# A change to a kernel

A Trainium2 kernel in Tile. Each change is traced through the code before it is run; then its result is given, and at the end why.

## The reference

~~~python
import math
import jax, jax.numpy as jnp
from jax import lax
import numpy as np
D_MODEL = 1024
BATCH = 1
SEQ = 2048
DEPTH = 1
D_CONV = D_MODEL
CONV_K = 3
D_SSM = D_MODEL
SSM_HEAD_DIM = 64
SSM_HEADS = D_SSM // SSM_HEAD_DIM
SSM_GROUPS = 2
HEADS_PER_GROUP = SSM_HEADS // SSM_GROUPS
D_STATE = 128
SSM_CONV_K = 4
CHUNK = 128
SSM_CONV_DIM = D_SSM + 2 * SSM_GROUPS * D_STATE
D_MIX = D_CONV + D_SSM
IN_COLS = 3 * D_CONV + D_SSM + SSM_CONV_DIM + SSM_HEADS
D_FF = 4 * D_MODEL
EPS = 1e-6
kernel_name = "hybrid_shortconv_ssd_parallel_groups"
def _rmsnorm(x, g):
    xf = x.astype(jnp.float32)
    y = xf * lax.rsqrt(jnp.mean(xf * xf, axis=-1, keepdims=True) + EPS)
    return (y * g.astype(jnp.float32)).astype(x.dtype)
def _causal_depthwise_conv(u, w):
    k, ch = w.shape
    return lax.conv_general_dilated(
        u, w[:, None, :].astype(u.dtype), window_strides=(1,), padding=[(k - 1, 0)],
        dimension_numbers=("NWC", "WIO", "NWC"), feature_group_count=ch)
def _ssd_chunked(x, dt, a, b, c):
    bsz, t = x.shape[:2]
    nc = t // CHUNK
    g, e, p, n = SSM_GROUPS, HEADS_PER_GROUP, SSM_HEAD_DIM, D_STATE
    xdt = (x * dt[..., None]).reshape(bsz, nc, CHUNK, g, e, p)
    adt = (dt * a).reshape(bsz, nc, CHUNK, g, e).transpose(0, 1, 3, 4, 2)
    bc = b.reshape(bsz, nc, CHUNK, g, n)
    cc = c.reshape(bsz, nc, CHUNK, g, n)
    cs = jnp.cumsum(adt, axis=-1)
    mask = jnp.tril(jnp.ones((CHUNK, CHUNK), dtype=bool))
    seg = jnp.where(mask, cs[..., :, None] - cs[..., None, :], -jnp.inf)
    decay_ls = jnp.exp(seg)
    scores = jnp.einsum("bclgn,bcsgn->bcgls", cc, bc)
    m = scores[:, :, :, None] * decay_ls
    y_diag = jnp.einsum("bcgels,bcsgep->bclgep", m, xdt)
    decay_to_end = jnp.exp(cs[..., -1:] - cs)
    states = jnp.einsum("bclgn,bcgel,bclgep->bcgepn", bc, decay_to_end, xdt)
    chunk_decay = jnp.exp(cs[..., -1])
    def step(carry, inp):
        s_c, d_c = inp
        return carry * d_c[..., None, None] + s_c, carry
    init = jnp.zeros((bsz, g, e, p, n), jnp.float32)
    _, prev = lax.scan(step, init, (jnp.moveaxis(states, 1, 0), jnp.moveaxis(chunk_decay, 1, 0)))
    prev = jnp.moveaxis(prev, 0, 1)
    y_off = jnp.einsum("bclgn,bcgepn,bcgel->bclgep", cc, prev, jnp.exp(cs))
    return (y_diag + y_off).reshape(bsz, t, SSM_HEADS, p)
def setup_inputs(seed: int = 0) -> dict:
    key = jax.random.key(seed)
    ks = jax.random.split(key, 20)
    f32 = jnp.float32
    nrm = lambda k, s, scale: jax.random.normal(k, s, f32) * scale
    gain = lambda k, s: 1.0 + 0.02 * jax.random.normal(k, s, f32)
    x = jax.random.normal(ks[0], (BATCH, SEQ, D_MODEL), f32)
    dt_min, dt_max = 1e-3, 1e-1
    u = jax.random.uniform(ks[6], (DEPTH, SSM_HEADS), f32)
    dt0 = jnp.exp(u * (math.log(dt_max) - math.log(dt_min)) + math.log(dt_min))
    dt_bias = dt0 + jnp.log(-jnp.expm1(-dt0))
    a_log = jnp.log(jax.random.uniform(ks[7], (DEPTH, SSM_HEADS), f32, 1.0, 16.0))
    return {
        "x": x,
        "norm_mix_pre": gain(ks[1], (DEPTH, D_MODEL)),
        "w_in": nrm(ks[2], (DEPTH, D_MODEL, IN_COLS), D_MODEL ** -0.5),
        "conv_a_w": nrm(ks[3], (DEPTH, CONV_K, D_CONV), CONV_K ** -0.5),
        "ssm_conv_w": nrm(ks[4], (DEPTH, SSM_CONV_K, SSM_CONV_DIM), SSM_CONV_K ** -0.5),
        "ssm_conv_b": nrm(ks[5], (DEPTH, SSM_CONV_DIM), 0.02),
        "dt_bias": dt_bias,
        "a_log": a_log,
        "d_skip": gain(ks[8], (DEPTH, SSM_HEADS)),
        "conv_out_norm": gain(ks[9], (DEPTH, D_CONV)),
        "ssm_out_norm": gain(ks[10], (DEPTH, D_SSM)),
        "w_out": nrm(ks[11], (DEPTH, D_MIX, D_MODEL), D_MIX ** -0.5),
        "norm_mix_post": gain(ks[12], (DEPTH, D_MODEL)),
        "norm_mlp_pre": gain(ks[13], (DEPTH, D_MODEL)),
        "w_up": nrm(ks[14], (DEPTH, D_MODEL, D_FF), D_MODEL ** -0.5),
        "w_down": nrm(ks[15], (DEPTH, D_FF, D_MODEL), D_FF ** -0.5),
        "norm_mlp_post": gain(ks[16], (DEPTH, D_MODEL)),
    }
def reference(x, norm_mix_pre, w_in, conv_a_w, ssm_conv_w, ssm_conv_b, dt_bias, a_log, d_skip,
              conv_out_norm, ssm_out_norm, w_out, norm_mix_post, norm_mlp_pre, w_up, w_down,
              norm_mlp_post):
    bsz, t, _ = x.shape
    split_at = [D_CONV, 2 * D_CONV, 3 * D_CONV, 3 * D_CONV + D_SSM,
                3 * D_CONV + D_SSM + SSM_CONV_DIM]
    for i in range(DEPTH):
        h = _rmsnorm(x, norm_mix_pre[i])
        proj = jnp.einsum("btd,de->bte", h, w_in[i])
        x_a, c_a, b_a, z, xbc, dt_raw = jnp.split(proj, split_at, axis=-1)
        y_a = b_a * _causal_depthwise_conv(c_a * x_a, conv_a_w[i])
        y_a = _rmsnorm(y_a, conv_out_norm[i])
        xbc = _causal_depthwise_conv(xbc, ssm_conv_w[i]) + ssm_conv_b[i].astype(xbc.dtype)
        xbc = jax.nn.silu(xbc)
        xs, bs, cs_ = jnp.split(xbc, [D_SSM, D_SSM + SSM_GROUPS * D_STATE], axis=-1)
        xs = xs.reshape(bsz, t, SSM_HEADS, SSM_HEAD_DIM).astype(jnp.float32)
        bs = bs.reshape(bsz, t, SSM_GROUPS, D_STATE).astype(jnp.float32)
        cs_ = cs_.reshape(bsz, t, SSM_GROUPS, D_STATE).astype(jnp.float32)
        dt = jax.nn.softplus(dt_raw.astype(jnp.float32) + dt_bias[i].astype(jnp.float32))
        a = -jnp.exp(a_log[i].astype(jnp.float32))
        y_s = _ssd_chunked(xs, dt, a, bs, cs_) + d_skip[i].astype(jnp.float32)[:, None] * xs
        y_s = y_s.reshape(bsz, t, D_SSM) * jax.nn.silu(z.astype(jnp.float32))
        y_s = _rmsnorm(y_s.reshape(bsz, t, SSM_GROUPS, D_SSM // SSM_GROUPS),
                       ssm_out_norm[i].reshape(SSM_GROUPS, D_SSM // SSM_GROUPS))
        y_s = y_s.reshape(bsz, t, D_SSM).astype(x.dtype)
        mix = jnp.einsum("bte,ed->btd", jnp.concatenate([y_a, y_s], axis=-1), w_out[i])
        x = x + _rmsnorm(mix, norm_mix_post[i])
        h = _rmsnorm(x, norm_mlp_pre[i])
        f = jnp.square(jax.nn.relu(jnp.einsum("btd,df->btf", h, w_up[i])))
        f = jnp.einsum("btf,fd->btd", f, w_down[i])
        x = x + _rmsnorm(f, norm_mlp_post[i])
    return x
_first_inputs = setup_inputs
def setup_inputs(seed=0):
    import zlib
    import numpy as np
    out = dict(_first_inputs(seed))
    spreads = {}
    factors = {'ssm_conv_b': 3.595,
     'd_skip': 8.0,
     'conv_out_norm': 5.491,
     'ssm_out_norm': 5.501,
     'norm_mix_post': 3.878,
     'norm_mlp_pre': 4.113,
     'norm_mlp_post': 4.954}
    for name, (base, spread) in spreads.items():
        noise = np.random.default_rng([zlib.crc32(name.encode()), seed]).standard_normal(out[name].shape)
        drawn = base * np.exp(spread * noise) if base else spread * noise
        out[name] = __import__('jax').numpy.asarray(drawn.astype(out[name].dtype))
    for name, factor in factors.items():
        out[name] = (out[name] * factor).astype(out[name].dtype)
    return out
_narrow_inputs = setup_inputs
def setup_inputs(seed=0):
    out = dict(_narrow_inputs(seed))
    wider = {'d_skip': 5.22,
     'conv_out_norm': 4.34,
     'ssm_out_norm': 4.44,
     'norm_mix_post': 3.07,
     'norm_mlp_pre': 3.43,
     'norm_mlp_post': 4.14}
    for name, times in wider.items():
        mean = out[name].mean()
        out[name] = (mean + times * (out[name] - mean)).astype(out[name].dtype)
    return out
_drawn_inputs = setup_inputs
def setup_inputs(seed=0):
    import zlib
    import numpy as np
    out = dict(_drawn_inputs(seed))
    spreads = {}
    factors = {}
    for name, (base, spread) in spreads.items():
        noise = np.random.default_rng([zlib.crc32(name.encode()), seed]).standard_normal(out[name].shape)
        drawn = base * np.exp(spread * noise) if base else spread * noise
        out[name] = __import__('jax').numpy.asarray(drawn.astype(out[name].dtype))
    for name, factor in factors.items():
        out[name] = (out[name] * factor).astype(out[name].dtype)
    return out
~~~

## The kernel

This version passes the check below. Parts that the changes do not touch are left out, as marked.

~~~python
from contextlib import ExitStack
import concourse.bass as bass
import concourse.tile as tile
from concourse import mybir
from concourse._compat import with_exitstack
from concourse.masks import make_identity
F32 = mybir.dt.float32
F32R = mybir.dt.float32r
AF = mybir.ActivationFunctionType
ALU = mybir.AluOpType
PSUM = bass.MemoryType.PSUM
DRAM = bass.MemoryType.DRAM
P = 128
T = 2048
D = 1024
KT = D // P
TB = 512
NB = T // TB
TT = TB // P
H = 16
HG = 8
HD = 64
FF = 4096
EPS = 1e-6
W = TT * H
C_GPRE, C_GMLP, C_GOUT, C_CA, C_CS, C_CB, C_DSK = 0, 8, 16, 32, 56, 104, 116
C_N = 124
C_ALL = 1536
BUFS = {
    "mm": 3, "ax": 5,
    "dtk": 1, "raw": 6, "wh": 9, "wl": 9, "hh": 8, "hl": 8, "xt": 6, "xtok": 2,
# ... lines 32 to 38 stand in the diff
                 chan, rows, hrow, out):
    nc = tc.nc
    V, S, G, PE, SY = nc.vector, nc.scalar, nc.gpsimd, nc.tensor, nc.sync
    sb = ctx.enter_context(tc.tile_pool(name="sb"))
    ps = ctx.enter_context(tc.tile_pool(name="ps", space=PSUM))
    dram = ctx.enter_context(tc.tile_pool(name="dram", bufs=1, space=DRAM))
    def big(tag, dt=F32):
        return sb.tile([P, 512], dt, tag=tag, name=tag, bufs=BUFS.get(tag, 1))
    def bank(tag="ax"):
        return ps.tile([P, 512], F32, tag=tag, name=tag, bufs=BUFS[tag])
    cst = sb.tile([P, C_ALL], F32, name="cst", bufs=1)
    used = [0]
    def cols(n, *dims):
        size = n
        for d in dims:
            size *= d
        a = cst[:, used[0]:used[0] + size]
        used[0] += size
        assert used[0] <= C_ALL
        return a.rearrange("p (a b) -> p a b", a=n) if dims else a
    ident, tri, after = cols(P), cols(P), cols(P)
    make_identity(nc, ident)
    ones, mhalf = cols(1), cols(TT)
    G.memset(ones, 1.0)
    G.memset(mhalf, -0.5)
    G.memset(tri, 1.0)
    G.affine_select(out=tri, in_=tri, pattern=[[1, P]], base=0, channel_multiplier=-1,
                    compare_op=ALU.is_ge, fill=0.0)
    G.memset(after, 1.0)
    G.affine_select(out=after, in_=after, pattern=[[-1, P]], base=-1, channel_multiplier=1,
                    compare_op=ALU.is_ge, fill=0.0)
    sel = cols(H)
    V.tensor_add(sel[:32], ident[:32, 0:H], ident[:32, H:2 * H])
    cp = cols(C_N)
    halo_a, halo_s = cols(KT, 2), cols(12, 3)
    G.memset(halo_a, 0.0)
    G.memset(halo_s, 0.0)
    x1_d = [dram.tile([P, D], F32, name=f"x1_{t}") for t in range(T // P)]
    h2_d = [dram.tile([P, KT, TB], F32, name=f"h2_{b}") for b in range(NB)]
    cs_d = [dram.tile([W, P], F32, name=f"cs{b}") for b in range(NB)]
    def split_half(src, tail=False):
        raw = big("raw")
        SY.dma_start(raw.rearrange("p (a b) -> p a b", a=src.shape[1]), src)
        hi, lo = big("twh" if tail else "wh", F32R), big("twl" if tail else "wl", F32R)
        S.copy(hi, raw)
        V.tensor_sub(lo, raw, hi.bitcast(F32))
        return hi, lo
    def split_cols(w, parts=(0, 1)):
        return [split_half(w[:, 4 * i:4 * i + 4, :]) for i in parts]
    def split_down(ff, tail=False):
        return [split_half(w_down[ff][:, j:j + 1, :], tail=tail) for j in range(2)]
    def rsqrt(dst, ss, n, tmp):
        V.tensor_scalar(tmp, ss, 1.0 / n, EPS, op0=ALU.mult, op1=ALU.add)
        G.tensor_tensor(dst, tmp, mhalf[:, :dst.shape[1]], op=ALU.pow)
    def norm_scale(halves, junk=None):
        s2, r = cols(3), cols(1)
        for i, h in enumerate(halves):
            S.activation(h if junk is None else big(junk), h, AF.Square,
                         accum_out=s2[:, i:i + 1])
        V.tensor_add(s2[:, 2:3], s2[:, 0:1], s2[:, 1:2])
        rsqrt(r, s2[:, 2:3], D, s2[:, 0:1])
        return r
    def hidden_norm(b):
        pb, rb = bank(), big("epx")
        for t in range(TT):
            tok = b * TT + t
            hs = []
            for i in range(2):
                xt = big("xtok" if b else "mix")
                SY.dma_start(xt, x[tok * P:(tok + 1) * P, i * 512:(i + 1) * 512])
                hs.append(xt)
            PE.matmul(pb[:, t * P:(t + 1) * P], lhsT=norm_scale(hs).broadcast_to([P, P]),
                      rhs=ident, start=True, stop=True)
        S.copy(rb, pb)
        return rb
    def hidden(b, rb):
        his, los = [], []
        for k in range(KT):
            xt = big("xt" if b else ("m", "row")[k % 2])
            SY.dma_start(xt, xT[:, k, b * TB:(b + 1) * TB])
            (G if b or k % 3 == 2 else V).tensor_tensor(xt, xt, rb, op=ALU.mult)
            gk = cp[:, C_GPRE + k:C_GPRE + k + 1]
            hi, lo = big("hh", F32R), big("hl", F32R)
            S.activation(hi, xt, AF.Copy, scale=gk)
            V.scalar_tensor_tensor(lo, xt, gk, hi.bitcast(F32), op0=ALU.mult, op1=ALU.subtract)
            his.append(hi)
            los.append(lo)
        return his, los
    def project(pt, w, act):
        ah, al = act
        for k in range(KT):
            wh, wl = w[k // 4]
            ks = slice((k % 4) * P, (k % 4 + 1) * P)
            PE.matmul(pt, lhsT=wh[:, ks], rhs=ah[k], start=(k == 0), stop=False)
            PE.matmul(pt, lhsT=wh[:, ks], rhs=al[k], start=False, stop=False)
            PE.matmul(pt, lhsT=wl[:, ks], rhs=ah[k], start=False, stop=(k == KT - 1))
    def out_half(k0, h, yh, yl, pts, rms=None):
        n, r = len(yh), None
        for i in range(n):
            if rms and i == n - 2:
                r = token_rms(*rms)
            wh, wl = split_half(w_out[k0 + i][:, h:h + 1, :])
            for t in range(TT):
                a, c = yh[i][:, t * P:(t + 1) * P], yl[i][:, t * P:(t + 1) * P]
                PE.matmul(pts[t], lhsT=a, rhs=wh, start=(i == 0), stop=False)
                PE.matmul(pts[t], lhsT=a, rhs=wl, start=False, stop=False)
                PE.matmul(pts[t], lhsT=c, rhs=wh, start=False, stop=(i == n - 1))
        return r
    def token_rms(sq, n):
        pt, r, tmp = bank(), cols(TT), cols(TT)
        for t in range(TT):
            PE.matmul(pt[:, t:t + 1], lhsT=sq[:, t * P:(t + 1) * P], rhs=ones,
                      start=True, stop=True)
        rsqrt(r, pt[:, :TT], n, tmp)
        return r
    def gain_split(v, i):
        g = cp[:, C_GOUT + i:C_GOUT + i + 1]
        hi, lo = big("yh", F32R), big("yl", F32R)
        S.activation(hi, v, AF.Copy, scale=g)
        V.scalar_tensor_tensor(lo, v, g, hi.bitcast(F32), op0=ALU.mult, op1=ALU.subtract)
        return hi, lo
    class Conv:
# ... lines 161 to 163 left out
        def tile(self, j, w0=None):
            if j == 0:
                self.ssacc = big("sq")
            px, pc, pb = bank("mm"), bank("mm"), bank("mm")
            for i, pt in enumerate((px, pc, pb)):
                w = w0[i] if w0 else split_cols(w_in[i * 8 + j])
                project(pt, w, self.act)
            u, v = big("u"), big("v")
            S.copy(u, px)
            V.tensor_tensor(u, pc, u, op=ALU.mult)
            w = cp[:, C_CA + 3 * j:C_CA + 3 * j + 3]
            S.activation(v, u, AF.Copy, scale=w[:, 2:3])
            for d in (1, 2):
                wd = w[:, 2 - d:3 - d]
                V.scalar_tensor_tensor(v[:, d:TB], u[:, 0:TB - d], wd, v[:, d:TB],
                                       op0=ALU.mult, op1=ALU.add)
                V.scalar_tensor_tensor(v[:, 0:d], halo_a[:, j, 2 - d:2], wd, v[:, 0:d],
                                       op0=ALU.mult, op1=ALU.add)
            V.tensor_copy(halo_a[:, j, :], u[:, TB - 2:TB])
            V.tensor_tensor(v, pb, v, op=ALU.mult)
            hi, lo = gain_split(v, j)
            self.yh.append(hi)
            self.yl.append(lo)
            if j == 0:
                S.square(self.ssacc, v)
            else:
                S.square(v, v)
                G.tensor_tensor(self.ssacc, self.ssacc, v, op=ALU.add)
        def out(self, h):
            if h == 0:
                for t in range(TT):
                    self.mix.append([big("mix") for _ in range(2)])
            pts = [bank() for _ in range(TT)]
            r = out_half(0, h, self.yh, self.yl, pts, None if h else (self.ssacc, D))
            self.ra = self.ra if h else r
            for t in range(TT):
                S.activation(self.mix[t][h], pts[t], AF.Copy, scale=self.ra[:, t:t + 1])
    carry = [None, None]
    def dt_stage(b, act):
        ah, al = act
        pt = bank("mm")
        for k in range(KT):
            wk = wdt[:, k * 32:k * 32 + P]
            PE.matmul(pt, lhsT=wk, rhs=ah[k], start=(k == 0), stop=False)
            PE.matmul(pt, lhsT=wk, rhs=al[k], start=False, stop=(k == KT - 1))
        raw = big("conv")
        S.copy(raw[:32], pt[:32])
        pd = bank()
        for c in range(TT):
            PE.matmul(pd[:, c * H:(c + 1) * H], lhsT=raw[:32, c * P:(c + 1) * P],
# ... lines 214 to 218 left out
        V.tensor_tensor(v3, pd[:, :W].rearrange("p (c h) -> p c h", h=H),
                        hb[:, 0:1, :].broadcast_to([P, TT, H]), op=ALU.add)
        V.scalar_tensor_tensor(u, v, -1.0, v, op0=ALU.mult, op1=ALU.min)
        S.activation(u, u, AF.Exp)
# ... lines 223 to 227 left out
        for n in (15, 13, 11, 9, 7, 5, 3):
            V.scalar_tensor_tensor(p, p, 1.0 / n, q, op0=ALU.add, op1=ALU.mult)
        V.scalar_tensor_tensor(p, p, 1.0, s, op0=ALU.add, op1=ALU.mult)
        V.tensor_scalar_max(v, v, 0.0)
        V.scalar_tensor_tensor(dt, p, 2.0, v, op0=ALU.mult, op1=ALU.add)
        V.tensor_tensor(adt.rearrange("p (c h) -> p c h", h=H),
                        dt.rearrange("p (c h) -> p c h", h=H),
                        abc.unsqueeze(1).broadcast_to([P, TT, H]), op=ALU.mult)
        pc = bank()
        PE.matmul(pc[:, :W], lhsT=tri, rhs=adt, start=True, stop=True)
        V.tensor_copy(cs, pc[:, :W])
        px = bank()
        PE.transpose(px[:W, :P], cs, ident)
        csT = scr[:W, 6 * W:6 * W + P]
        V.tensor_copy(csT, px[:W, :P])
        SY.dma_start(cs_d[b], csT)
        pe = bank()
        PE.matmul(pe[:, :W], lhsT=after, rhs=adt, start=True, stop=True)
        PE.matmul(pe[:, W:2 * W], lhsT=ones.broadcast_to([P, P]), rhs=adt, start=True, stop=True)
        dec = keep[:, 2 * W:4 * W]
        S.activation(dec, pe[:, :2 * W], AF.Exp)
        return dt, cs, dec.rearrange("p (a b) -> p a b", a=2)
    def conv_tile(ci, pt, tag):
        v, dst = big("conv"), big(tag)
        w = cp[:, C_CS + 4 * ci:C_CS + 4 * ci + 4]
        S.activation(v, pt, AF.Identity, scale=w[:, 3:4], bias=cp[:, C_CB + ci:C_CB + ci + 1])
        for d in (1, 2, 3):
            wd = w[:, 3 - d:4 - d]
            V.scalar_tensor_tensor(v[:, d:TB], pt[:, 0:TB - d], wd, v[:, d:TB],
                                   op0=ALU.mult, op1=ALU.add)
            V.scalar_tensor_tensor(v[:, 0:d], halo_s[:, ci, 3 - d:3], wd, v[:, 0:d],
                                   op0=ALU.mult, op1=ALU.add)
        V.tensor_copy(halo_s[:, ci, :], pt[:, TB - 3:TB])
        S.activation(dst, v, AF.Silu)
        return dst
    class Group:
        def __init__(self, b, g, act, dts, mix):
# ... lines 265 to 267 left out
            self.pre = [None] * TT
        def proj(self, wt):
            pt = bank("mm")
# ... lines 271 to 274 left out
        def btrans(self):
            pt = bank()
            for c in range(TT):
                PE.transpose(pt[:, c * P:(c + 1) * P], self.bT[:, c * P:(c + 1) * P], ident)
            self.bh, self.bl = big("bk", F32R), big("bk", F32R)
            S.copy(self.bh, pt)
# ... lines 281 to 283 left out
        def xproj(self, j):
            if j == 0:
                self.xdt = [big("xdt") for _ in range(TT)]
            self.xs.append(conv_tile(4 * self.g + j, self.proj(32 + 4 * self.g + j), "xs"))
        def xtrans(self, j):
            xs, pt = self.xs[j], bank()
            for c in range(TT):
                PE.transpose(pt[:, c * P:(c + 1) * P], xs[:, c * P:(c + 1) * P], ident)
            h0 = 8 * self.g + 2 * j
            for c in range(TT):
                V.tensor_tensor(
                    self.xdt[c][:, j * P:(j + 1) * P].rearrange("p (e d) -> p e d", e=2),
                    pt[:, c * P:(c + 1) * P].rearrange("p (e d) -> p e d", e=2),
                    self.dt[:, c * H + h0:c * H + h0 + 2].unsqueeze(2).broadcast_to([P, 2, HD]),
                    op=ALU.mult)
        def zproj(self, j):
            z = big("z")
            S.activation(z, self.proj(24 + 4 * self.g + j), AF.Silu)
            self.z.append(z)
        def prep(self, c):
            cl = slice(c * P, (c + 1) * P)
            sc = bank()
            PE.matmul(sc[:, :P], lhsT=self.bT[:, cl], rhs=self.cT[:, cl], start=True, stop=True)
# ... lines 307 to 309 left out
            V.tensor_tensor(scm, sc[:, :P], tri, op=ALU.mult)
            ms, cts = [], []
            for hf in range(2):
                h0 = 8 * self.g + 4 * hf
                row, m = big("row"), big("m")
                row3 = row.rearrange("p (h l) -> p h l", h=4)
                m3 = m.rearrange("p (h l) -> p h l", h=4)
                r0 = c * H + h0
                SY.dma_start(row, cs_d[self.b][r0:r0 + 4, :].rearrange("(o a) b -> o (a b)", o=1)
                             .broadcast_to([P, 512]))
                for e in range(4):
                    V.tensor_scalar(m3[:, e, :], row3[:, e, :], self.cs[:, r0 + e:r0 + e + 1], 0.0,
                                    op0=ALU.subtract, op1=ALU.min)
                S.activation(m, m, AF.Exp)
                if self.b or c:
                    S.activation(row, row, AF.Exp)
                    G.tensor_tensor(row3, row3, self.cT[:, cl].unsqueeze(1).broadcast_to([P, 4, P]),
                                    op=ALU.mult)
                V.tensor_tensor(m3, m3, scm.unsqueeze(1).broadcast_to([P, 4, P]), op=ALU.mult)
                ms.append(m3)
                cts.append(row3)
            self.pre[c] = ms, cts
        def core(self, c):
            b, g = self.b, self.g
            cl = slice(c * P, (c + 1) * P)
            first = b == 0 and c == 0
            last = b == NB - 1 and c == TT - 1
            old = carry[g]
            ms, cts = self.pre[c]
            xdt = self.xdt[c]
            yp = bank()
            for j in range(4):
                for e in range(2):
                    h = 2 * j + e
                    PE.matmul(yp[64 * e:64 * e + 64, j * P:(j + 1) * P],
                              lhsT=xdt[:, h * HD:(h + 1) * HD], rhs=ms[h // 4][:, h % 4, :],
                              start=True, stop=first)
                if not first:
                    for e in range(2):
                        h = 2 * j + e
                        PE.matmul(yp[64 * e:64 * e + 64, j * P:(j + 1) * P],
                                  lhsT=old[:, h * HD:(h + 1) * HD], rhs=cts[h // 4][:, h % 4, :],
                                  start=False, stop=True)
            if not last:
# ... lines 354 to 358 left out
                xd, sps, new = big("xd"), bank(), big("carry")
                G.tensor_tensor(heads(xd), heads(xdt), per_head(0), op=ALU.mult)
                xh, xl = big("xdh", F32R), big("xdl", F32R)
                S.copy(xh, xd)
                V.tensor_sub(xl, xd, xh.bitcast(F32))
                PE.matmul(sps, lhsT=self.bh[:, cl], rhs=xh, start=True, stop=False)
                PE.matmul(sps, lhsT=self.bh[:, cl], rhs=xl, start=False, stop=False)
                PE.matmul(sps, lhsT=self.bl[:, cl], rhs=xh, start=False, stop=True)
                if first:
                    V.tensor_copy(new, sps)
                else:
                    V.tensor_tensor(heads(new), heads(old), per_head(1), op=ALU.mult)
                    V.tensor_tensor(new, new, sps, op=ALU.add)
                carry[g] = new
            for j in range(4):
                V.scalar_tensor_tensor(self.xs[j][:, cl], self.xs[j][:, cl],
                                       cp[:, C_DSK + 4 * g + j:C_DSK + 4 * g + j + 1],
                                       yp[:, j * P:(j + 1) * P], op0=ALU.mult, op1=ALU.add)
        def gate(self, j):
            y = self.xs[j]
            V.tensor_tensor(y, y, self.z[j], op=ALU.mult)
            hi, lo = gain_split(y, 8 + 4 * self.g + j)
            self.yh.append(hi)
            self.yl.append(lo)
            if j == 0:
                self.sqs = big("sq")
                S.square(self.sqs, y)
            else:
                S.square(y, y)
                G.tensor_tensor(self.sqs, self.sqs, y, op=ALU.add)
        def out(self, h):
            pts = [bank() for _ in range(TT)]
            r = out_half(8 + 4 * self.g, h, self.yh, self.yl, pts, None if h else (self.sqs, 512))
            self.rs = self.rs if h else r
            for t in range(TT):
                mh = self.mix[t][h]
                V.scalar_tensor_tensor(mh, pts[t], self.rs[:, t:t + 1], mh,
                                       op0=ALU.mult, op1=ALU.add)
    def post_norm(m, tok):
        r = norm_scale(m, "eph")
        for i in range(2):
            G.tensor_tensor(m[i], m[i], gpost[i], op=ALU.mult)
            xt = big("epx")
            SY.dma_start(xt, x[tok * P:(tok + 1) * P, i * 512:(i + 1) * 512])
            V.scalar_tensor_tensor(m[i], m[i], r, xt, op0=ALU.mult, op1=ALU.add)
            S.dma_start(x1_d[tok][:, i * 512:(i + 1) * 512], m[i])
        r2 = norm_scale(m, "eph")
        for i in range(2):
            S.activation(m[i], m[i], AF.Copy, scale=r2)
    def mlp_input(m, tok):
        for i in range(2):
            pt = bank()
            for k in range(4):
                PE.transpose(pt[:, k * P:(k + 1) * P], m[i][:, k * P:(k + 1) * P], ident)
            ht = big("eph")
            S.copy(ht, pt)
            t = tok % TT
            S.dma_start(h2_d[tok // TT][:, i * 4:(i + 1) * 4, t * P:(t + 1) * P],
                        ht.rearrange("p (k t) -> p k t", k=4))
    PB = 2 * TB
    NP = FF // P // 2
# ... lines 420 to 429 stand in the diff
             ("bk", "bk", "bT", "cT", "scm", "xd", "xdh", "xdl"),
             ("xdt",) * 4 + ("conv",) * 2 + ("carry",) * 2, ("xs",) * 6 + ("u", "v"),
             ("z",) * 4 + ("xtok", "xtok", "dts", "wdt"))
# ... lines 433 to 459 stand in the diff
        eng.tensor_tensor(t1, b12, b11, op=ALU.subtract)
        eng.tensor_tensor(t2, b22, t1, op=ALU.subtract)
        eng.tensor_tensor(t3, b22, b12, op=ALU.subtract)
        eng.tensor_tensor(t4, b21, t2, op=ALU.subtract)
        return b11, b21, b22, t4, t1, t2, t3
    def hidden_sums(g, k):
        raw = {}
        for j in range(2):
            gk = cp[:, C_GMLP + 4 * j + k:C_GMLP + 4 * j + k + 1]
            for q in range(2):
# ... lines 470 to 476 stand in the diff
        out = [[None] * 4 for _ in B7]
        for i in ORDER:
            for k in range(4):
                raw = big("xt")
                SY.dma_start(raw, hs_d[g][i][k])
                out[i][k] = split(raw, home(i, k))
        return out
    gpost = [big("gain") for _ in range(2)]
    for i in range(2):
        SY.dma_start(gpost[i], rows[0:1, i * 512:(i + 1) * 512].broadcast_to([P, 512]))
    pend = []
    def drain(n):
        for _ in range(min(n, len(pend))):
            pend.pop(0)()
    rb = hidden_norm(0)
    SY.dma_start(cp, chan)
    w0 = [split_cols(w_in[8 * i], (0,)) for i in range(3)]
    act = hidden(0, rb)
    w0 = [w0[i] + split_cols(w_in[8 * i], (1,)) for i in range(3)]
    hb = cols(2, H)
    SY.dma_start(hb, hrow.broadcast_to([P, 2, H]))
    wdt = big("wdt", F32R)
    V.tensor_scalar_mul(wdt[:, KT * 32:KT * 32 + 96], ident[:, :96], 0.0)
    wraw = cols(KT, H)
    SY.dma_start(wraw, w_dt)
    w3 = wdt[:, :KT * 32].rearrange("p (k c) -> p k c", k=KT)
    V.tensor_copy(w3[:, :, 0:H], wraw)
    V.tensor_sub(w3[:, :, H:2 * H], wraw, w3[:, :, 0:H].bitcast(F32))
    abc = cols(H)
    S.activation(abc, hb[:, 1, :], AF.Exp)
    V.tensor_scalar_mul(abc, abc, -1.0)
    for b in range(NB):
        mix = []
        A = Conv(act, mix)
        A.tile(0, None if b else w0)
        drain(1)
        dts = dt_stage(b, act)
        A.tile(1)
        drain(1)
        g0 = Group(b, 0, act, dts, mix)
        g0.bproj()
        g0.cproj()
        A.tile(2)
        drain(1)
        g0.btrans()
        g0.xproj(0)
        A.tile(3)
        drain(2)
        g0.xtrans(0)
        g0.xproj(1)
        A.tile(4)
        drain(2)
        g0.xtrans(1)
        g0.xproj(2)
# ... lines 531 to 546 left out
        A.out(0)
        g0.core(2)
        g0.zproj(2)
        g0.core(3)
        g0.zproj(3)
        g1 = Group(b, 1, act, dts, mix)
        g1.bproj()
        A.out(1)
        g1.cproj()
        g1.btrans()
        for j in range(4):
            g0.gate(j)
        g1.xproj(0)
        g1.prep(0)
        g1.xproj(1)
        g1.xtrans(0)
        g1.prep(1)
        g1.xproj(2)
        g1.xtrans(1)
        if b + 1 < NB:
            rb = hidden_norm(b + 1)
        g1.xproj(3)
        g1.xtrans(2)
        g1.zproj(0)
        g1.xtrans(3)
        g1.zproj(1)
        g1.core(0)
        g1.prep(2)
        g1.core(1)
        g1.prep(3)
        g1.zproj(2)
        g1.core(2)
        g1.zproj(3)
        g1.core(3)
        for h in range(2):
            g0.out(h)
        if b + 1 < NB:
            act = hidden(b + 1, rb)
        for j in range(4):
            g1.gate(j)
        for h in range(2):
            pend.append(lambda g1=g1, h=h: g1.out(h))
        ea = [lambda mix=mix, b=b, t=t: post_norm(mix[t], b * TT + t) for t in range(TT)]
        eb = [lambda mix=mix, b=b, t=t: mlp_input(mix[t], b * TT + t) for t in range(TT)]
        pend += [ea[0], ea[1], eb[0], ea[2], eb[1], ea[3], eb[2], eb[3]]
        if b >= NB - 2:
            pend += [lambda g=b - NB + 2, k=k: hidden_sums(g, k) for k in range(4)]
    gmlp = [big("gain") for _ in range(2)]
    for i in range(2):
        S.dma_start(gmlp[i], rows[1:2, i * 512:(i + 1) * 512].broadcast_to([P, 512]))
    def up_weights(p):
        raw = {}
        for i in range(2):
            for j in range(2):
# ... lines 601 to 607 stand in the diff
            for k in range(2):
# ... lines 609 to 619 stand in the diff
            for k in range(4):
                ks = slice(k * P, (k + 1) * P)
                (wh, wl), (hh, hl) = wb7[i], hb7[i][k]
                PE.matmul(pt, lhsT=wh[:, ks], rhs=hh, start=(k == 0), stop=False)
                PE.matmul(pt, lhsT=wh[:, ks], rhs=hl, start=False, stop=False)
                PE.matmul(pt, lhsT=wl[:, ks], rhs=hh, start=False, stop=(k == 3))
            return pt
        def plus(a, pt):
# ... lines 628 to 705 stand in the diff
        for p in range(NP):
# ... lines 707 to 718 stand in the diff
    import numpy as np
    import concourse.bacc as bacc
    from concourse.bass_utils import run_bass_kernel_spmd
    def f(a):
        return np.ascontiguousarray(a)
    def cols(v):
        return np.asarray(v).reshape(-1, P).T
    x2 = np.asarray(x)[0]
    wi = np.asarray(w_in)[0]
    win_t = wi[:, :44 * P].reshape(KT, P, 44, P).transpose(2, 1, 0, 3)
    wdt_t = wi[:, 44 * P:].reshape(KT, P, H).transpose(1, 0, 2)
    wo_t = np.asarray(w_out)[0].reshape(16, P, 2, 512)
    wu_t = np.asarray(w_up)[0].reshape(KT, P, FF // P, P).transpose(2, 1, 0, 3)
    wd_t = np.asarray(w_down)[0].reshape(FF // P, P, 2, 512)
    chan = np.concatenate([
        cols(norm_mix_pre[0]), cols(norm_mlp_pre[0]), cols(conv_out_norm[0]), cols(ssm_out_norm[0]),
        np.asarray(conv_a_w)[0].reshape(3, 8, P).transpose(2, 1, 0).reshape(P, 24),
        np.asarray(ssm_conv_w)[0].reshape(4, 12, P).transpose(2, 1, 0).reshape(P, 48),
        cols(ssm_conv_b[0]), cols(np.repeat(np.asarray(d_skip)[0], HD))], axis=1)
    arrays = {
        "x": f(x2), "xT": f(x2.T.reshape(KT, P, T).transpose(1, 0, 2)), "w_in": f(win_t),
        "w_dt": f(wdt_t), "w_out": f(wo_t), "w_up": f(wu_t), "w_down": f(wd_t), "chan": f(chan),
        "rows": f(np.stack([np.asarray(norm_mix_post)[0], np.asarray(norm_mlp_post)[0]])),
        "hrow": f(np.stack([np.asarray(dt_bias)[0], np.asarray(a_log)[0]])[None]),
    }
    nc = bacc.Bacc("TRN2", target_bir_lowering=False, num_devices=1)
    aps = {k: nc.dram_tensor(k + "_dram", a.shape, mybir.dt.from_np(a.dtype),
                             kind="ExternalInput").ap() for k, a in arrays.items()}
    aps["out"] = nc.dram_tensor("out_dram", (T, D), F32, kind="ExternalOutput").ap()
    with tile.TileContext(nc, auto_bufs=True) as tc:
        hybrid_layer(tc, **aps)
    r = run_bass_kernel_spmd(nc, [{k + "_dram": a for k, a in arrays.items()}], core_ids=[0])
    return r.results[0]["out_dram"].reshape(1, T, D)
~~~

## The check

Each version is built for the chip and then run in the instruction-level simulator with its race detector on. The run must end, and the outputs must be finite and agree with the reference within bounds. A version can fail by a data race, a semaphore race, a deadlock, NaN or inf, wrong values, a read of memory that it has not written, or a refusal by the build. The simulator fills memory that was never written with NaN and refuses most reads of bytes that still belong to an earlier tile. Tile gives a tile its slot at its first write; tiles of one tag take their slots in the order in which the code first writes them, while other ready work may be reordered; a deadlock over slots is found when the kernel is built.

## Change 1, to the kernel above

~~~diff
--- before.py
+++ after.py
@@ -32,7 +32,7 @@
     "u": 1, "v": 1, "yh": 8, "yl": 8, "sq": 2,
     "conv": 2, "bk": 2, "xs": 6, "xdt": 5, "z": 4, "row": 4, "m": 4, "carry": 3,
     "mix": 8, "epx": 2, "eph": 3, "gain": 2,
-    "us": 4, "uc": 7, "acc": 30, "fx": 2,
+    "us": 4, "uc": 10, "fs": 4, "acc": 32,
 }
 @with_exitstack
 def hybrid_layer(ctx: ExitStack, tc: tile.TileContext, x, xT, w_in, w_dt, w_out, w_up, w_down,
@@ -420,10 +420,10 @@
     NG = T // PB
     B7 = range(7)
     ORDER = (0, 1, 5, 6, 4, 2, 3)
-    f_d = [[[dram.tile([P, TB], F32, name=f"f{g}_{f}_{q}") for q in range(2)]
-            for f in range(FF // P)] for g in range(NG)]
-    dn_d = [[[dram.tile([P, 512], F32, name=f"dn{p}_{i}_{s}") for s in range(2)]
-             for i in B7] for p in range(NP)]
+    f_d = [[[dram.tile([P, TB], F32, name=f"f{g}_{p}_{i}") for i in B7]
+            for p in range(NP)] for g in range(NG)]
+    dn_d = [[dram.tile([P, 512], F32, name=f"dn{p}_{i}") if i > 2 else None for i in B7]
+            for p in range(NP)]
     hs_d = [[[dram.tile([P, TB], F32, name=f"hs{g}_{i}_{k}") for k in range(4)]
              for i in B7] for g in range(NG)]
     HOMES = (("hh",) * 8, ("hl",) * 8, ("row",) * 4 + ("m",) * 4,
@@ -433,27 +433,26 @@
     def home(i, n):
         tags = HOMES[ORDER.index(i)]
         return tags[2 * n], tags[2 * n + 1]
-    def ring(i):
-        return "wh", "wl"
     def split(v, tags):
         hi, lo = (big(t, F32R) for t in tags)
         S.copy(hi, v)
         V.tensor_sub(lo, v, hi.bitcast(F32))
         return hi, lo
-    def left(a11, a12, a21, a22, tags, eng):
+    def left(a11, a12, a21, a22, eng):
+        ring = "wh", "wl"
         out = [None] * 7
-        out[0] = split(a11, tags(0))
-        out[1] = split(a12, tags(1))
+        out[0] = split(a11, ring)
+        out[1] = split(a12, ring)
         s1, s2, s3, s4 = (big("us") for _ in range(4))
         eng.tensor_tensor(s1, a21, a22, op=ALU.add)
         eng.tensor_tensor(s2, s1, a11, op=ALU.subtract)
-        out[5] = split(s2, tags(5))
+        out[5] = split(s2, ring)
         eng.tensor_tensor(s3, a11, a21, op=ALU.subtract)
-        out[6] = split(s3, tags(6))
-        out[4] = split(s1, tags(4))
+        out[6] = split(s3, ring)
+        out[4] = split(s1, ring)
         eng.tensor_tensor(s4, a12, s2, op=ALU.subtract)
-        out[2] = split(s4, tags(2))
-        out[3] = split(a22, tags(3))
+        out[2] = split(s4, ring)
+        out[3] = split(a22, ring)
         return out
     def right_sums(b11, b12, b21, b22, eng):
         t1, t2, t3, t4 = (big("us") for _ in range(4))
@@ -470,7 +469,7 @@
                 raw[j, q] = big("xt")
                 SY.dma_start(raw[j, q], h2_d[2 * g + q][:, 4 * j + k, :])
                 S.activation(raw[j, q], raw[j, q], AF.Copy, scale=gk)
-        blocks = right_sums(raw[0, 0], raw[0, 1], raw[1, 0], raw[1, 1], G)
+        blocks = right_sums(raw[0, 0], raw[0, 1], raw[1, 0], raw[1, 1], V if g else G)
         for i in ORDER:
             S.dma_start(hs_d[g][i][k], blocks[i])
     def hidden_blocks(g):
@@ -601,7 +600,7 @@
                 raw[i, j] = big("raw")
                 SY.dma_start(raw[i, j].rearrange("p (a b) -> p a b", a=4),
                              w_up[2 * p + i][:, 4 * j:4 * j + 4, :])
-        return left(raw[0, 0], raw[0, 1], raw[1, 0], raw[1, 1], ring, G)
+        return left(raw[0, 0], raw[0, 1], raw[1, 0], raw[1, 1], V)
     def down_weights(p):
         raw = {}
         for j in range(2):
@@ -609,11 +608,10 @@
                 raw[j, k] = big("raw")
                 SY.dma_start(raw[j, k].rearrange("p (a b) -> p a b", a=1),
                              w_down[2 * p + j][:, k:k + 1, :])
-        blocks = right_sums(raw[0, 0], raw[0, 1], raw[1, 0], raw[1, 1], G)
+        blocks = right_sums(raw[0, 0], raw[0, 1], raw[1, 0], raw[1, 1], V)
         for i in ORDER:
-            halves = split(blocks[i], ring(i))
-            for s in range(2):
-                SY.dma_start(dn_d[p][i][s], halves[s].bitcast(F32))
+            if i > 2:
+                SY.dma_start(dn_d[p][i], blocks[i])
     def up(g, p, hb7, wb7):
         def product(i):
             pt = bank("mm")
@@ -628,78 +626,121 @@
             c = big("uc")
             V.tensor_tensor(c, a, pt, op=ALU.add)
             return c
-        def store(c, i, q):
+        def relu2(c):
             S.activation(c, c, AF.Relu)
             S.square(c, c)
-            S.dma_start(f_d[g][2 * p + i][q], c)
+            return c
+        def save(i, c, q):
+            q.dma_start(f_d[g][p][i], c)
+        def summed(i, a, b, op):
+            c = big("fs")
+            G.tensor_tensor(c, a, b, op=op)
+            save(i, c, G)
+            return c
         s1 = big("uc")
         S.copy(s1, product(0))
-        store(plus(s1, product(1)), 0, 0)
+        a11 = relu2(plus(s1, product(1)))
+        save(0, a11, S)
         u2 = plus(s1, product(5))
         u3 = plus(u2, product(6))
         p5 = product(4)
         u4 = plus(u2, p5)
-        c22 = plus(u3, p5)
-        store(c22, 1, 1)
-        store(plus(u4, product(2)), 0, 1)
-        store(plus(u3, product(3)), 1, 0)
-    def down_load(p, m):
-        out = [None] * 7
+        a22 = relu2(plus(u3, p5))
+        save(3, a22, S)
+        a21 = relu2(plus(u4, product(2)))
+        t1 = summed(4, a21, a22, ALU.add)
+        t2 = summed(5, t1, a11, ALU.subtract)
+        summed(6, a11, a21, ALU.subtract)
+        a12 = relu2(plus(u3, product(3)))
+        save(1, a12, S)
+        summed(2, a12, t2, ALU.subtract)
+    LATE = 6
+    ROUND = (("hh",), ("hl",)), (("row",) * 4 + ("m",) * 4, ("xdt",) * 4 + ("z",) * 4)
+    step = [0]
+    def down_operands(i, p):
+        n = step[0]
+        step[0] += 1
+        raw = big("raw")
+        if i > 2:
+            SY.dma_start(raw, dn_d[p][i])
+        else:
+            SY.dma_start(raw.rearrange("p (a b) -> p a b", a=1),
+                         w_down[2 * p + (i > 0)][:, i // 2:i // 2 + 1, :])
+        w = split(raw, ("wh", "wl"))
+        f = []
+        for g in range(NG):
+            raw = big("xt")
+            SY.dma_start(raw, f_d[g][p][i])
+            f.append(split(raw, [r[n % len(r)] for r in ROUND[g]]))
+        return f, w
+    def half(m, s2, tok, i, eng):
+        S.activation(big("us"), m, AF.Square, accum_out=s2[:, i:i + 1])
+        eng.tensor_tensor(m, m, gmlp[i], op=ALU.mult)
+    def finish(m, s2, tok):
+        r = cols(1)
+        V.tensor_add(s2[:, 2:3], s2[:, 0:1], s2[:, 1:2])
+        rsqrt(r, s2[:, 2:3], D, s2[:, 0:1])
+        for i in range(2):
+            xt = big("uc")
+            SY.dma_start(xt, x1_d[tok][:, i * 512:(i + 1) * 512])
+            V.scalar_tensor_tensor(xt, m[i], r, xt, op0=ALU.mult, op1=ALU.add)
+            (SY, S)[i].dma_start(out[tok * P:(tok + 1) * P, i * 512:(i + 1) * 512], xt)
+    def down_stage():
+        sites = [(g, t) for g in range(NG) for t in range(TT)]
+        u, w, c, s2 = {}, {}, {}, {}
+        def add(dst, a, pt):
+            dst = big("acc") if dst is None else dst
+            V.tensor_tensor(dst, a, pt, op=ALU.add)
+            return dst
+        def close(i, k, pt):
+            g, t = k
+            tok = 2 * g * TT + t
+            if i == 0:
+                u[k] = big("acc")
+                S.copy(u[k], pt)
+            elif i == 1:
+                c[k] = add(None, u[k], pt)
+                s2[k] = cols(3)
+                half(c[k], s2[k], tok, 0, G)
+            elif i == 5:
+                add(u[k], u[k], pt)
+            elif i == 6:
+                w[k] = add(None, u[k], pt)
+            elif i == 4:
+                u[k] = add(u[k], u[k], pt), add(None, w[k], pt)
+            elif i == 2:
+                add(u[k][0], u[k][0], pt)
+                half(u[k][0], s2[k], tok, 1, V)
+                finish([c[k], u[k][0]], s2[k], tok)
+                s2[k] = cols(3)
+                half(u[k][1], s2[k], tok + TT, 1, G)
+            else:
+                add(w[k], w[k], pt)
+                half(w[k], s2[k], tok + TT, 0, V)
+                finish([w[k], u[k][1]], s2[k], tok + TT)
         for i in ORDER:
-            hi, lo = (big(t, F32R) for t in home(i, 2 + m))
-            SY.dma_start(hi.bitcast(F32), dn_d[p][i][0])
-            SY.dma_start(lo.bitcast(F32), dn_d[p][i][1])
-            out[i] = hi, lo
-        return out
-    def f_load(g, p, m):
-        raw = {}
-        for q in range(2):
-            for j in range(2):
-                raw[q, j] = big("raw")
-                SY.dma_start(raw[q, j], f_d[g][2 * p + j][q])
-        return left(raw[0, 0], raw[0, 1], raw[1, 0], raw[1, 1], lambda i: home(i, m), G)
-    def down(ps_, g, acc, last):
-        first = ps_[0] == 0
-        fb = [f_load(g, p, m) for m, p in enumerate(ps_)]
-        wb = [down_load(p, m) for m, p in enumerate(ps_)]
-        todo = [(i, t) for i in ORDER for t in range(TT)]
-        if last and g == NG - 1:
-            todo.sort(key=lambda it: it[1])
-        for n, (i, t) in enumerate(todo):
-            ts = slice(t * P, (t + 1) * P)
-            pt = bank(("ax", "mm")[n % 2])
-            for m in range(len(ps_)):
-                (fh, fl), (wh, wl) = fb[m][i], wb[m][i]
-                PE.matmul(pt, lhsT=fh[:, ts], rhs=wh, start=(m == 0), stop=False)
-                PE.matmul(pt, lhsT=fh[:, ts], rhs=wl, start=False, stop=False)
-                PE.matmul(pt, lhsT=fl[:, ts], rhs=wh, start=False, stop=(m == len(ps_) - 1))
-            if first:
-                acc[i, t] = big("acc")
-                S.copy(acc[i, t], pt)
-            else:
-                V.tensor_tensor(acc[i, t], acc[i, t], pt, op=ALU.add)
-            if last and i == ORDER[-1]:
-                combine(g, acc, t)
-    def combine(g, acc, t):
-        p1, p2, p3, p4, p5, p6, p7 = (acc[i, t] for i in B7)
-        G.tensor_tensor(p2, p1, p2, op=ALU.add)
-        V.tensor_tensor(p6, p1, p6, op=ALU.add)
-        V.tensor_tensor(p7, p6, p7, op=ALU.add)
-        G.tensor_tensor(p6, p6, p5, op=ALU.add)
-        V.tensor_tensor(p5, p7, p5, op=ALU.add)
-        V.tensor_tensor(p4, p7, p4, op=ALU.add)
-        G.tensor_tensor(p3, p6, p3, op=ALU.add)
-        tok = 2 * g * TT + t
-        finish([p2, p3], tok)
-        finish([p4, p5], tok + TT)
-    def finish(m, tok):
-        r = norm_scale(m, "fx")
-        for i in range(2):
-            (G, V)[i].tensor_tensor(m[i], m[i], gmlp[i], op=ALU.mult)
-            xt = big("fx")
-            SY.dma_start(xt, x1_d[tok][:, i * 512:(i + 1) * 512])
-            V.scalar_tensor_tensor(m[i], m[i], r, xt, op0=ALU.mult, op1=ALU.add)
-            S.dma_start(out[tok * P:(tok + 1) * P, i * 512:(i + 1) * 512], m[i])
+            late = LATE if i == ORDER[-1] else 0
+            banks = {k: bank("mm" if n < 3 else "ax") for n, k in enumerate(sites)}
+            def mac(p, ops, k):
+                (fh, fl), (wh, wl) = ops[0][k[0]], ops[1]
+                ts = slice(k[1] * P, (k[1] + 1) * P)
+                PE.matmul(banks[k], lhsT=fh[:, ts], rhs=wh, start=(p == 0), stop=False)
+                PE.matmul(banks[k], lhsT=fh[:, ts], rhs=wl, start=False, stop=False)
+                PE.matmul(banks[k], lhsT=fl[:, ts], rhs=wh, start=False, stop=(p == NP - 1))
+            kept = []
+            for p in range(NP):
+                ops = down_operands(i, p)
+                if p >= NP - late:
+                    kept.append((p, ops))
+                    continue
+                for k in sites:
+                    mac(p, ops, k)
+                    if p == NP - 1:
+                        close(i, k, banks[k])
+            for k in sites if kept else ():
+                for p, ops in kept:
+                    mac(p, ops, k)
+                close(i, k, banks[k])
     ahead = list(range(NP))
     for g in range(NG):
         hb7 = hidden_blocks(g)
@@ -707,12 +748,9 @@
             wb7 = up_weights(p)
             up(g, p, hb7, wb7)
             drain(1)
-            if 2 < p < NP - 2 and p % 3 != 2:
+            if (3 <= p <= 13 and p % 2 == 1 - g) or (g and p in (3, 7, 11, 14)):
                 down_weights(ahead.pop(0))
-    for g in range(NG):
-        acc = {}
-        for p in range(0, NP, 2):
-            down((p, p + 1), g, acc, p + 2 == NP)
+    down_stage()
 def kernel(x, norm_mix_pre, w_in, conv_a_w, ssm_conv_w, ssm_conv_b, dt_bias, a_log, d_skip,
            conv_out_norm, ssm_out_norm, w_out, norm_mix_post, norm_mlp_pre, w_up, w_down,
            norm_mlp_post):
~~~

### Trace

1. Hunks, in order.
   - BUFS: `uc` goes 7 to 10, `fs` 4 is new, `acc` goes 30 to 32, `fx` goes.
   - DRAM: `f_d` becomes `[g][p][i]` with seven operand blocks; `dn_d` becomes one tile per `(p, i)` for `i > 2` only.
   - `left` fixes its tags to `wh`/`wl` and loses `tags`; `ring` goes.
   - `hidden_sums` and `up_weights` change the engine of their sums.
   - `down_weights` stores unsplit blocks 3 to 6 on SY.
   - `up` keeps its four results, forms the left sums on G in `fs`, and stores seven blocks.
   - The down stage is rewritten: eight PSUM banks per product, operands rebuilt per `(i, p)`, tags `raw`, `xt`, `wh`, `wl`, `hh`, `hl`, `row`, `m`, `xdt`, `z`, `us`, `uc`, `acc`.
   - The driver's condition for `down_weights(ahead.pop(0))` changes, and `down_stage()` is called once.

2. Space. The bufs values in the passing code already sum past a partition, with `auto_bufs=True` in force, so the total cannot be formed from these lines. No finding is drawn.

3. Is each block saved in `up` the right left operand? The old `store(c, i, q)` put ff tile `i`, token half `q`, and the old `f_load` passed `raw[q, j]` as a11, a12, a21, a22. So the first result, `(0,0)`, is a11; `(1,1)` is a22; `u4` plus product 2, `(0,1)`, is a21; `u3` plus product 3, `(1,0)`, is a12. The new names agree. `left` has out[4] = a21+a22, out[5] = that minus a11, out[6] = a11−a21, out[2] = a12 minus out[5]. The `summed` calls give 4, 5, 6, 2 in those forms, and `save` gives 0, 3, 1. All seven entries of `f_d[g][p]` are written for g 0 and 1 and p 0 to 15. Closed.

4. Slots in `up`. One call first-writes eight `uc` tiles (s1, a11, u2, u3, u4, a22, a21, a12) against 10 slots, and four `fs` tiles against 4. The last reader of each lies inside the same call, so the next call's tiles wait only on work already issued. G reads and writes SBUF only; PSUM is read by S and V. Closed.

5. Right operands. `right_sums` returns b11, b21, b22, t4, t1, t2, t3 as blocks 0 to 6. `down_operands` loads blocks 0 to 2 from `w_down[2 * p + (i > 0)][:, i // 2:i // 2 + 1, :]`: i=0 gives tile 0 half 0, i=1 tile 1 half 0, i=2 tile 1 half 1. These are b11, b21, b22. Blocks 3 to 6 come from `dn_d[p][i]`. Index mapping closed. Who writes those bytes for every p is the next question.

6. How many `down_weights` calls happen? `ahead = list(range(NP))`, with `NP = FF // P // 2` = 4096/128/2 = 16, so sixteen pops are needed, covering p = 0 to 15.
   The old test, `2 < p < NP - 2 and p % 3 != 2`, held for p = 3, 4, 6, 7, 9, 10, 12, 13. That is 8 per g, 16 over two g, which matches.
   The new test is `(3 <= p <= 13 and p % 2 == 1 - g) or (g and p in (3, 7, 11, 14))`.
   - g = 0 needs p % 2 == 1: p = 3, 5, 7, 9, 11, 13, six pops (0 to 5). The second clause is off, since g is 0.
   - g = 1 needs p % 2 == 0: p = 4, 6, 8, 10, 12, five. The second clause adds 3, 7, 11, 14, four. None is counted twice: 3, 7, 11 are odd, and 14 is above 13. Nine pops (6 to 14).
   The total is 15. At the end `ahead` still holds `[15]`.

7. Could 15 be popped elsewhere? `ahead` is defined just before this loop, the rest of the loop is printed, and `down_stage()` follows directly. The lines left out all stand earlier. In `down_stage`, nothing calls `down_weights`. The only write of `dn_d` is `SY.dma_start(dn_d[p][i], blocks[i])` inside `down_weights`. So `dn_d[15][3]` to `dn_d[15][6]` are never written.

8. Are they read? `for i in ORDER` runs 0, 1, 5, 6, 4, 2, 3. For i = 0 and 1 the weights come from `w_down`. At i = 5, p runs to 15 and `down_operands(5, 15)` executes `SY.dma_start(raw, dn_d[p][i])` on `dn_d[15][5]`, since 5 > 2. That load reads a DRAM tile with no writer. It does not depend on the schedule. The data would go through `split` into the matmuls of all eight sites and then into `u`.

9. PSUM in the down stage. `banks` takes three `mm` and five `ax`, all eight banks, held across the 16 p. Each bank gets one group: start at p == 0, stop at p == 15. One group per bank fits the Trainium skill's PSUM page, where a first matmul clears the bits of its whole bank. The next product's first matmul on a bank waits for that bank's `close` reader. Closed.

10. Late operands at i = 3: six p are kept. That needs six `wh`/`wl` of 9, six `hh`/`hl` of 8, and, through n % 8, at most four each of `row`, `m`, `xdt` (of 5) and `z`, each with 4 or more slots. `raw` and `xt` free after their split. No circular wait appears. Closed.

11. Combination. i=0 makes u, 1 makes c11, 5 adds to u, 6 makes w, and 4 turns u into the pair (u4, c22). i=2 finishes c11 and c12 at `tok`; i=3 finishes c21 and c22 at `tok + TT`. That is the old `combine`. `acc` gets 4 tiles for each of 8 sites, 32 in 32 slots. Columns: 16 × (3 + 1) = 64, the same as the old 16 `norm_scale` calls. Closed.

12. Ranking. The one fault is certain on every schedule: 15 calls for 16 pairs, met at i = 5, p = 15 as a load from `dn_d[15][5]`, which nothing wrote. The forecast is a read of never-written memory. Less likely, the same gap would be reported as NaN from the filled DRAM, or as a refusal by the builder of a tile without a writer.

Verdict before the run: it reads memory that it has not written, or goes out of bounds (chance of passing: 2 in 100).

### Result

The version produced NaN or inf.

~~~text
NonfiniteError: dn15_5_387 has 65536 nan elements, 100%
~~~

## Trying a fix

Steps 6 to 8 found it: `dn15_5_387` is `dn_d[15][5]`, and its 65536 NaN elements are the whole 128 by 512 tile. A repair must supply a sixteenth call; the driver's condition is the place, because `NP` and the reader are right.

~~~diff
--- before.py
+++ after.py
@@ -749,5 +749,5 @@
             up(g, p, hb7, wb7)
             drain(1)
-            if (3 <= p <= 13 and p % 2 == 1 - g) or (g and p in (3, 7, 11, 14)):
+            if (3 <= p <= 13 and p % 2 == 1 - g) or (g and p in (3, 7, 9, 11, 14)):
                 down_weights(ahead.pop(0))
     down_stage()
~~~

With p = 9 added, g = 1 makes ten pops and g = 0 six, so `ahead` ends empty and blocks 3 to 6 of pair 15 are stored at g = 1, p = 14. The call adds four `raw` and four `us` tiles, freed after its sums and stores, as in its neighbours. No new tile shape appears. The remaining risk is a fault at the end of product 5, in products 6, 4, 2 or 3, or in the final norms, that the NaN hid; steps 9 to 11 speak against it. Chance of passing: 88 in 100.

The patched version passed the check.

The run confirms the count: ten pops with g = 1 and six with g = 0 empty `ahead`, and the products, combination and norms behind the missing blocks agree with the reference. The patched version was not run on a chip. The patch cures the fault and gives up no part of the change; it adds the one call that the condition lacked. Popping what is left of `ahead` just before `down_stage()` is another place to mend.

## Why change 1 failed

Work deferred through a list is complete only when each entry is popped before its own result is read. Here nothing but the paced call pops the list, so its condition must hold as often as the list has entries. The printed condition and `ahead = list(range(NP))` decide. Before the change, `2 < p < NP - 2 and p % 3 != 2` held eight times for each g, so the 16 pairs were all stored.

By the code a chip would be harmed too: it would multiply by whatever bytes that DRAM held. That is not run.

The trace in hindsight. The cause was reached in step 6, whose count holds on recount, and step 8 also named the exact tile of the first bad load. Step 12 ranked the outcome wrongly: it put a report of never-written memory first and called NaN "Less likely", while the message reports the NaN fill of that tile. That settles how an unwritten DRAM tile shows up here. The failing version got through the build, where a deadlock over slots is found, so none arose from the slots of step 10; the failing run did not settle step 9, on banks. The patched version keeps the same down stage and passed, which bears both out for the simulator. No deciding step rested on left-out lines.

To carry over. When a change rewrites the condition that paces deferred work from a list, count its true trips over every loop value, add any pops made elsewhere, and compare the total with the list's length, then check that each later read has a producer.
